# A change to a kernel

A Trainium2 kernel in Tile for eight cores. Each change is traced through the code before it is run; then its result is given, and at the end why.

## The inputs

From the reference program:

~~~python
D_MODEL = 2048
BATCH = 1
SEQ = 256
DEPTH = 1
CHUNK = 64
EPS = 1e-6
NEG_INF = -1e30
GMLP_BLOCK = 128
GMLP_GROUPS = 8
GMLP_WIDTH = 1024
GMLP_GROUP_DIM = GMLP_WIDTH // GMLP_GROUPS
ATT_HEADS = 16
ATT_HEAD_DIM = 64
ATT_WIDTH = ATT_HEADS * ATT_HEAD_DIM
LEFT_CHUNKS = 8
BAND = LEFT_CHUNKS + 1
MAX_REL = 256
N_BRANCH = 2
IN_COLS = 2 * GMLP_WIDTH + 3 * ATT_WIDTH + N_BRANCH * D_MODEL
N_GROUPS = 4
EXPERTS_PER_GROUP = 8
TOP_K = 2
D_EXPERT = 512
N_MOD = 6
kernel_name = 'hybrid_gmlp_bandattn_hmoe_adaln'
_drawn_inputs = setup_float32
def setup_float32(seed: int = 0) -> dict:
    key = jax.random.key(0)
    ks = jax.random.split(key, 24)
    f32 = jnp.float32
    L, D = DEPTH, D_MODEL
    def nrm(k, shape, scale):
        return jax.random.normal(k, shape, f32) * scale
    return {
        'x': nrm(ks[0], (BATCH, SEQ, D), 1.0),
        'c': nrm(ks[1], (BATCH, D), 1.0),
        'ada_w': nrm(ks[2], (L, D, N_MOD * D), 0.5 * D ** -0.5),
        'ada_b': nrm(ks[3], (L, N_MOD * D), 0.02),
        'norm1_g': 1.0 + nrm(ks[4], (L, D), 0.1),
        'w_in': nrm(ks[5], (L, D, IN_COLS), D ** -0.5),
        'gmlp_ln_g': 1.0 + nrm(ks[6], (L, GMLP_WIDTH), 0.1),
        'gmlp_ln_b': nrm(ks[7], (L, GMLP_WIDTH), 0.02),
        'gmlp_w_s': nrm(ks[8], (L, GMLP_GROUPS, GMLP_BLOCK, GMLP_BLOCK), GMLP_BLOCK ** -0.5),
        'gmlp_b_s': 1.0 + nrm(ks[9], (L, GMLP_GROUPS, GMLP_BLOCK), 0.1),
        'rel_bias': nrm(ks[10], (L, ATT_HEADS, 2 * MAX_REL + 1), 0.5),
        'w_branch_a': nrm(ks[11], (L, GMLP_WIDTH, D), GMLP_WIDTH ** -0.5),
        'w_branch_b': nrm(ks[12], (L, ATT_WIDTH, D), ATT_WIDTH ** -0.5),
        'w_out': nrm(ks[13], (L, D, D), D ** -0.5),
        'norm2_g': 1.0 + nrm(ks[14], (L, D), 0.1),
        'w_group': nrm(ks[15], (L, D, N_GROUPS), D ** -0.5),
        'w_expert': nrm(ks[16], (L, N_GROUPS, D, EXPERTS_PER_GROUP), D ** -0.5),
        'w1': nrm(ks[17], (L, N_GROUPS, EXPERTS_PER_GROUP, D, D_EXPERT), D ** -0.5),
        'w3': nrm(ks[18], (L, N_GROUPS, EXPERTS_PER_GROUP, D, D_EXPERT), D ** -0.5),
        'w2': nrm(ks[19], (L, N_GROUPS, EXPERTS_PER_GROUP, D_EXPERT, D), D_EXPERT ** -0.5),
        'final_g': 1.0 + nrm(ks[20], (D,), 0.1),
    }
def setup_float32(seed=0):
    import zlib
    import numpy as np
    out = dict(_drawn_inputs(seed))
    spreads = {}
    factors = {'ada_b': 2.756,
     'gmlp_ln_g': 4.019,
     'gmlp_ln_b': 30.306,
     'gmlp_b_s': 4.245,
     'rel_bias': 3.328}
    for name, (base, spread) in spreads.items():
        noise = np.random.default_rng([zlib.crc32(name.encode()), seed]).standard_normal(out[name].shape)
        drawn = base * np.exp(spread * noise) if base else spread * noise
        out[name] = jnp.asarray(drawn.astype(out[name].dtype))
    for name, factor in factors.items():
        out[name] = (out[name] * factor).astype(out[name].dtype)
    return out
def setup_inputs():
    return {k: jnp.asarray(v).astype(jnp.bfloat16) for k, v in setup_float32(0).items()}
~~~

## The kernel

This version passes the check below. Parts that the changes do not touch are left out, as marked.

~~~python
import contextlib
import concourse.bass as bass
from concourse import mybir
from concourse.masks import make_identity
from concourse.replica_groups import CoreAddress, get_dma_mask_from_physical, logical_to_physical_core_id
G = [list(range(8))]
F32 = mybir.dt.float32
BF = mybir.dt.bfloat16
ALU = mybir.AluOpType
AF = mybir.ActivationFunctionType
AX = mybir.AxisListType
EPS = 1e-6
DEPTH = 3
BUFS = 24
CAP = 128
WIN = 80
NEG = -1e30
def input_shard_spec():
    ax = ("core_a", "core_b", "hbm")
    pair = ("core_a", "core_b")
    return {
        "x": (None, "hbm", None),
        "norm2_g": (None, ax),
        "gmlp_ln_g": (None, pair),
        "gmlp_ln_b": (None, pair),
# ... lines 26 to 38 left out
class Stream:
    def __init__(self, tc, pool, bufs):
        self.tc, self.nc, self.pool, self.bufs = tc, tc.nc, pool, bufs
        self.srcs, self.tiles, self.used, self.gone, self.dmas = [], [], 0, set(), []
    def load(self, dst, src, depth=DEPTH):
        d = self.nc.sync.dma_start(out=dst, in_=src)
        if len(self.dmas) >= depth:
            self.tc.add_manual_dep(d.ins, self.dmas[-depth].ins.name, mybir.DependencyInfo(mybir.DependencyClass.Sync, mybir.DependencyReason.DATA), reason="queue depth")
        self.dmas.append(d)
    def add(self, shape, src, cut=1):
        self.srcs.append((shape, src, cut))
        return len(self.srcs) - 1
    def pump(self):
        while len(self.tiles) < len(self.srcs) and len(self.tiles) < self.used + self.bufs:
            shape, src, cut = self.srcs[len(self.tiles)]
            t = self.pool.tile(shape, BF, name=f"w{len(self.tiles)}", tag="w")
            n = shape[1] // cut
            for i in range(cut):
                if len(shape) == 4 and i:
                    for k in (0, 2):
                        self.load(t[:, i, k:k + 2], src[:, i, k:k + 2], DEPTH + 2)
                elif len(shape) == 4:
                    self.load(t[:, i], src[:, i], DEPTH + 1)
                else:
                    sl = slice(i * n, (i + 1) * n)
                    self.load(t[:, sl], src[:, sl])
            self.tiles.append(t)
    def get(self, i):
        assert i < len(self.tiles), (i, len(self.tiles))
        return self.tiles[i]
    def done(self, i):
        self.gone.add(i)
        while self.used in self.gone:
            self.used += 1
        self.pump()
def kernel(tc, ins, outs):
    nc = tc.nc
    out = outs[0]
    pid = nc.sync.partition_id()
    pv = nc.vector.partition_id()
    V, A, P_, GP = nc.vector, nc.scalar, nc.tensor, nc.gpsimd
    ET = mybir.EngineType
    with contextlib.ExitStack() as st:
        wpool = st.enter_context(tc.tile_pool(name="w", bufs=BUFS))
        sb = st.enter_context(tc.tile_pool(name="sb", bufs=1))
        ps = st.enter_context(tc.tile_pool(name="ps", bufs=8, space=bass.MemoryType.PSUM))
        st.enter_context(tc.manual_schedule(engines={ET.SP, ET.PE, ET.DVE, ET.Activation}))
        def T(shape, dt=F32, name=None, bufs=1, tag=None):
            return sb.tile(shape, dt, name=name, tag=tag or name, bufs=bufs)
        def PS(shape, dt=F32, name="p"):
            return ps.tile(shape, dt, name=name, tag="ps")
        def xchg(dst, src, name, rearrange=None):
            with tc.collective(replica_groups=G, shared_outs=[dst], sems=1, stream=name) as cc:
                (recv,) = cc.sems
                kw = {"rearrange": "R p S f -> S p R f"} if rearrange else {"repeat": "R p f -> S p R f"}
                cc.remote_dma_broadcast_einops(dst, src, remote_sem=recv, **kw)
                cc.wait_inc(recv, 16, acquire=[dst])
        PIECES = [range(i, i + 2) for i in (2, 0, 4, 6)]
        def spread(dst, src, name):
            with tc.collective(replica_groups=G, shared_outs=[dst[:]], sems=4, stream=name) as cc:
                sems = cc.sems
                for arm in tc.SwitchCoreId([ET.Pool], n=128):
                    me = arm.logical % 8
                    phys = [logical_to_physical_core_id(arm.logical - me + i, arm.node_id_4) for i in range(8)]
                    for recv, slots in zip(sems, PIECES):
                        taken, moves = 0, []
                        for i in slots:
                            r = (me // 2 ^ (3, 2, 1, 0)[i // 2]) * 2 + i % 2
                            reach = get_dma_mask_from_physical(phys[me], phys[r]) & ~taken
                            n = 4 if slots[0] < 4 else 8
                            free = [e for e in range(16) if reach >> e & 1][:n]
                            assert len(free) == n
                            mask = sum(1 << e for e in free)
                            taken |= mask
                            a = CoreAddress.from_physical(phys[r])
                            moves.append(bass.RemoteDMATransfer(dma_engine_mask=mask, srcs=[src[:, i]],
                                                                dsts=[bass.Dst(dst[:, r ^ me], rid=a.rid, pnc=a.pnc, write_sem=recv.sem)]))
                        cc.remote_dma_fused(moves)
                for recv, q, n in zip(sems, (4, 6, 2, 0), (8, 8, 16, 16)):
                    cc.wait_inc(recv, n, acquire=[dst[:, q:q + 2]])
        def swap(dst, src, name):
            with tc.collective(replica_groups=G, shared_outs=[dst], sems=1, stream=name) as cc:
                (recv,) = cc.sems
                for arm in tc.SwitchCoreId([ET.Pool], n=128):
                    me = arm.logical % 8
                    here, there = (logical_to_physical_core_id(arm.logical - me + i, arm.node_id_4) for i in (me, me ^ 1))
                    a = CoreAddress.from_physical(there)
                    mask = get_dma_mask_from_physical(here, there)
                    assert mask == 0xffff
                    cc.remote_dma_fused([bass.RemoteDMATransfer(dma_engine_mask=mask, srcs=[src], dsts=[bass.Dst(dst, rid=a.rid, pnc=a.pnc, write_sem=recv.sem)])])
                cc.wait_inc(recv, 16, acquire=[dst])
        def blocks(p):
            b = p // 2
            b1 = p // 4 * 2 + (b + 1) % 2
            return [(b1 + 2) % 4, (b + 2) % 4, b1, b]
        ws = Stream(tc, wpool, BUFS)
        x, ada, win = ins["x"], ins["ada_w"], ins["w_in"]
        xt = T([128, 2, 2048], BF, "xt", tag="b8", bufs=3)
        ws.load(xt[:, 0, :], x[0])
        def adat(part):
            c = bass.ds(pid * 256 + part * 2048, 256)
            return [ws.add([128, 8, 256], ada[0, h * 1024:(h + 1) * 1024, c].rearrange("(k p) f -> p k f", p=128)) for h in range(2)]
        odd = pid % 2
        def wcol(base, step):
            c = bass.ds((pid // 2) * 256 + base + odd * step, 256)
            return [ws.add([128, 8, 256], win[0, h * 1024:(h + 1) * 1024, c].rearrange("(k p) f -> p k f", p=128)) for h in range(2)]
        adaA = [adat(i) for i in range(2)]
        wv, wq, wk = wcol(1024, 3072), wcol(0, 2048), wcol(3072, 0)
        wgt = [ws.add([128, 8, 256], win[0, h * 1024:(h + 1) * 1024, bass.ds(pid * 256 + b, 256)].rearrange("(k p) f -> p k f", p=128))
               for b in (5120, 7168) for h in range(2)]
        wa = ws.add([128, 8, 256], ins["w_branch_a"][0].rearrange("(k p) f -> p k f", p=128))
        wb = ws.add([128, 8, 256], ins["w_branch_b"][0].rearrange("(k p) f -> p k f", p=128))
        wo = [ws.add([128, 8, 256], ins["w_out"][0, h * 1024:(h + 1) * 1024, :].rearrange("(k p) f -> p k f", p=128)) for h in range(2)]
        adaB = [adat(i) for i in range(2, 5)]
        adaC = [adat(5)]
        W1, W3, W2 = {}, {}, {}
        pblk = blocks(pid)
        def expert(d, name, g):
            if name != "w2":
                d[g] = [ws.add([128, 4, 512], ins[name][0, g, 0, h * 512:(h + 1) * 512, :].rearrange("(k p) f -> p k f", p=128)) for h in range(4)]
            else:
                d[g] = []
                for j in range(4):
                    cols = ins[name][0, g, 0, :, bass.ds(pblk[j] * 512, 512)]
                    if g == 3 and j == 3:
                        d[g].append(ws.add([128, 2, 4, 256], cols.rearrange("(k p) (c f) -> p c k f", p=128, c=2), 2))
                    else:
                        d[g].append(ws.add([128, 4, 512], cols.rearrange("(k p) f -> p k f", p=128), 2 if g == 3 and j == 2 else 1))
        for g in range(4):
            expert(W1, "w1", g)
            if g:
                expert(W2, "w2", g - 1)
            expert(W3, "w3", g)
        expert(W2, "w2", 3)
        ws.pump()
        rows = T([116, 128], BF, "rows")
        crow = T([16, 128], BF, "crow")
        A.dma_start(out=crow[:], in_=ins["c"][0].rearrange("(n f) -> n f", f=128))
        A.dma_start(out=rows[0:96, :], in_=ins["ada_b"][0].rearrange("(n f) -> n f", f=128))
        A.dma_start(out=rows[96:112, :], in_=ins["norm1_g"][0].rearrange("(n f) -> n f", f=128))
        A.dma_start(out=rows[112:114, :], in_=ins["norm2_g"][0].rearrange("(n f) -> n f", f=128))
        idf = T([128, 128], F32, "idf")
        make_identity(nc, idf[:])
        mhalf = T([128, 2], F32, "mhalf")
        GP.memset(mhalf[:], -0.5)
        one1 = T([128, 1], F32, "one1")
        V.memset(one1[:], 1.0)
        epsc = T([128, 1], F32, "epsc")
        V.memset(epsc[:], EPS)
        wsrc = T([128, 512], BF, "wsrc")
        V.memset(wsrc[:], 0.0)
        onesb = T([128, 128], BF, "onesb")
        V.memset(onesb[:], 1.0)
        eights = T([128, 128], BF, "eights")
        V.memset(eights[:], 640.0 / WIN)
        fives = T([128, 128], BF, "fives")
        V.memset(fives[:], 640.0 / CAP)
        onesf = T([128, 128], F32, "onesf")
        V.memset(onesf[:], 1.0)
        aT = [T([128, 4, 128], BF, f"aT{g}") for g in range(4)]
        for t in aT:
            V.memset(t[:], 0.0)
        S4 = T([64, 2, 4, 128], BF, "S4", tag="t2")
        V.memset(S4[:], 0.0)
        GP.affine_select(out=S4[:], in_=S4[:], compare_op=ALU.not_equal, fill=1.0, base=0, pattern=[[-128, 2], [1, 4], [-1, 128]], channel_multiplier=4)
        idb = T([128, 128], BF, "idb")
        V.tensor_copy(idb[:], idf[:])
        dum = T([128, 1], F32, "dum")
        A.activation(dum[:], one1[:], AF.Gelu)
        def rsqrt(dst, src):
            GP.tensor_tensor(out=dst, in0=src, in1=mhalf[:], op=ALU.pow)
        def warm(n):
            p = PS([128, 512], F32, "warm")
            for _ in range(n):
                P_.matmul(p[:], lhsT=wsrc[:, 0:128], rhs=wsrc[:], start=True, stop=True)
        pcT = PS([128, 16], BF, "pcT")
        P_.transpose(pcT[:], crow[:], idb[0:16, 0:16])
        th = T([128, 16], F32, "th")
        A.activation(th[:], pcT[:], AF.Tanh, scale=0.5)
        ch = T([128, 16], F32, "ch")
        V.tensor_scalar(ch[:], pcT[:], 0.5, None, op0=ALU.mult)
        cs = T([128, 16], BF, "cs")
        V.scalar_tensor_tensor(cs[:], in0=th[:], scalar=1.0, in1=ch[:], op0=ALU.add, op1=ALU.mult)
        rp = PS([128, 116], BF, "rp")
        P_.transpose(rp[:], rows[:], idb[0:116, 0:116])
        vecs = T([128, 116], F32, "vecs")
        V.tensor_copy(vecs[:, 0:114], rp[:, 0:114])
        abo = T([128, 6, 1, 2], F32, "abo")
        V.tensor_copy(abo[:], vecs[:, 0:96].rearrange("p (a s t) -> p a s t", a=6, s=8)[:, :, bass.ds(pv, 1), :])
        swap(xt[:, 1, :], xt[:, 0, :], "x")
        ss = T([128, 3], F32, "ss")
        scr = T([128, 2048], BF, "scr", tag="b4", bufs=4)
        scr1 = T([128, 1024], BF, "scr1", tag="b4", bufs=4)
        scr2 = T([128, 256], BF, "scr2")
        rin = T([128, 2], F32, "rin")
        rstd1 = T([128, 2], F32, "rstd1")
        xn = T([128, 2, 2048], BF, "xn", tag="b8", bufs=3)
        xo = T([128, 2, 256], BF, "xo")
        A.activation(scr[:], xt[:, 0, :], AF.Square, accum_out=ss[:, 0:1])
        A.activation(scr[:, 0:1024], xt[:, 1, 0:1024], AF.Square, accum_out=ss[:, 1:2])
        for tt in range(2):
            place = bass.ds(1 - pv % 2 if tt else pv % 2, 1)
            if tt:
                V.scalar_tensor_tensor(scr1[:], in0=xt[:, 1, 1024:], scalar=1.0, in1=xt[:, 1, 1024:], op0=ALU.mult, op1=ALU.mult, accum_out=ss[:, 2:3])
                V.tensor_tensor(out=ss[:, 1:2], in0=ss[:, 1:2], in1=ss[:, 2:3], op=ALU.add)
            V.tensor_scalar(rin[:, tt:tt + 1], ss[:, tt:tt + 1], 1.0 / 2048, EPS, op0=ALU.mult, op1=ALU.add)
            GP.tensor_tensor(out=rstd1[:, tt:tt + 1], in0=rin[:, tt:tt + 1], in1=mhalf[:, 0:1], op=ALU.pow)
            V.tensor_scalar(xn[:, place, :], xt[:, tt:tt + 1, :], rstd1[:, tt:tt + 1], None, op0=ALU.mult)
            V.tensor_copy(xo[:, place, :], xt[:, tt:tt + 1, bass.ds(pv * 256, 256)])
        def modulate(p, tiles, i, h):
            w = ws.get(tiles[i][h])
            for dt in range(2):
                for k in range(8):
                    P_.matmul(p[:, i, dt:dt + 1], lhsT=w[:, k, dt * 128:(dt + 1) * 128], rhs=cs[:, h * 8 + k:h * 8 + k + 1],
                              start=i == h == dt == k == 0, stop=i == len(tiles) - 1 and h == dt == 1 and k == 7)
            ws.done(tiles[i][h])
        def own(p, m0, name):
            n = p.shape[1]
            m = T([128, 2 * n], F32, name)
            V.tensor_tensor(out=m[:].rearrange("p (a t) -> p a t", t=2), in0=p[:], in1=abo[:, m0:m0 + n, 0, :], op=ALU.add)
            return m
        psA = PS([128, 2, 2], F32, "psA")
        hT0 = T([128, 16, 256], BF, "hT0", tag="b8", bufs=3)
        def xposes(q):
            tp = PS([128, 4, 256], BF, "tp")
            for j in range(4):
                for tt in range(2):
                    k = q * 4 + j
                    P_.transpose(tp[:, j, tt * 128:(tt + 1) * 128], xn[:, tt, k * 128:(k + 1) * 128], idb[:])
            if q % 2:
                A.copy(hT0[:, q * 4:q * 4 + 4, :], tp[:])
            else:
                V.tensor_copy(hT0[:, q * 4:q * 4 + 4, :], tp[:])
        modulate(psA, adaA, 0, 0)
        modulate(psA, adaA, 0, 1)
        modulate(psA, adaA, 1, 0)
        modulate(psA, adaA, 1, 1)
        mAs = own(psA, 0, "mAs")
        mAr = T([128, 8, 4], F32, "mAr")
        xchg(mAr[:], mAs[:], "modA")
        for q in range(4):
            xposes(q)
        wsp = T([64, 2, 2, 128], BF, "wsp")
        GP.dma_start(out=wsp[:], in_=ins["gmlp_w_s"][0].rearrange("g (p e) s -> p g e s", e=2))
        brow = T([1, 4, 256], BF, "brow")
        for i, src in enumerate((ins["gmlp_ln_g"][:, :], ins["gmlp_ln_b"][:, :], ins["gmlp_b_s"][0].rearrange("g t -> (g t)").unsqueeze(0), ins["final_g"][:].unsqueeze(0))):
            GP.dma_start(out=brow[:, i, :], in_=src)
        H = T([128, 4, 256], BF, "H", tag="s1")
        H32 = T([32, 4, 352], BF, "H32", tag="s5")
        rb = ins["rel_bias"][0, 0:4, :]
        GP.dma_start(out=H32[:], in_=bass.AP(rb.tensor, rb.offset + 129, [[1, 32], [513, 4], [1, 352]]))
        alt = T([128, 2, 8], F32, "alt")
        GP.memset(alt[:], 0.0)
        GP.memset(alt[:, 0, 0:8:2], 1.0)
        GP.memset(alt[:, 1, 1:8:2], 1.0)
        bitc = T([128, 6, 8], F32, "bitc")
        GP.memset(bitc[:], 0.0)
        for b in range(3):
            for i, v in ((b, 1.0), (3 + b, -1.0)):
                GP.memset(bitc[:, i, :].rearrange("p (h c l) -> p h c l", c=2, l=1 << b)[:, :, 1], v)
        J = T([128, 128], BF, "J")
        GP.memset(J[:], 0.0)
        GP.affine_select(out=J[:], in_=J[:], compare_op=ALU.not_equal, fill=1.0, base=-127, pattern=[[1, 128]], channel_multiplier=1)
        U = T([128, 128], BF, "U")
        GP.memset(U[:], 1.0)
        GP.affine_select(out=U[:], in_=U[:], compare_op=ALU.is_gt, fill=0.0, base=0, pattern=[[1, 128]], channel_multiplier=-1)
        iot = T([128, 128], BF, "iot")
        GP.iota(iot[:], pattern=[[1, 128]], base=1, channel_multiplier=0, allow_small_or_imprecise_dtypes=True)
        ball = T([128, 4, 256], BF, "ball")
        for i in range(2):
            p = PS([128, 512], F32, "pbr")
            P_.matmul(p[:], lhsT=onesb[0:1, :], rhs=brow[:, 2 * i:2 * i + 2, :], start=True, stop=True)
            A.copy(ball[:, 2 * i:2 * i + 2, :], p[:].rearrange("p (a b) -> p a b", a=2))
        lng, lnb, fgb = ball[:, 0, :], ball[:, 1, :], ball[:, 3, :]
        bsb = ball[:, 2, :].rearrange("p (g t) -> p g t", g=2)
        for i in range(2):
            p = PS([128, 2, 256], F32, "pH")
            for b in range(4):
                P_.matmul(p[32 * b:32 * b + 32], lhsT=idb[0:32, 0:32], rhs=H32[:, 2 * i:2 * i + 2, 32 * b:32 * b + 256], start=True, stop=True, tile_position=(0, 32 * b))
            A.copy(H[:, 2 * i:2 * i + 2, :], p[:])
        warm(5)
        mA = T([128, 32], F32, "mA")
        V.tensor_copy(mA[:].rearrange("p (a r t) -> p r a t", a=2, r=8), mAr[:].rearrange("p r (a t) -> p r a t", a=2))
        A1 = T([128, 16], F32, "A1")
        V.scalar_tensor_tensor(A1[:], in0=mA[:, 16:32], scalar=1.0, in1=vecs[:, 96:112], op0=ALU.add, op1=ALU.mult)
        hT = T([128, 16, 256], BF, "hT", tag="b8", bufs=3)
        for k in range(16):
            if k % 4 == 3:
                A.activation(hT[:, k, :], hT0[:, k, :], AF.Identity, bias=mA[:, k:k + 1], scale=A1[:, k:k + 1])
            else:
                V.tensor_scalar(hT[:, k, :], hT0[:, k, :], A1[:, k:k + 1], mA[:, k:k + 1], op0=ALU.mult, op1=ALU.add)
        role = T([128, 2, 1], F32, "role")
        V.tensor_copy(role[:], alt[:, :, bass.ds(pv, 1)])
        isg, isa = role[:, 0], role[:, 1]
        bits = T([128, 6, 1], F32, "bits")
        V.tensor_copy(bits[:], bitc[:, :, bass.ds(pv, 1)])
        vblk = blocks(pv)
        def tokmajor(w, tt):
            p = PS([128, 256], F32, "ptm")
            for k in range(16):
                P_.matmul(p[:], lhsT=hT[:, k, tt * 128:(tt + 1) * 128], rhs=ws.get(w[k // 8])[:, k % 8, :], start=k == 0, stop=k == 15)
            return p
        def chmajor(w, hf):
            p = PS([128, 256], F32, "pcm")
            for k in range(16):
                P_.matmul(p[:], lhsT=ws.get(w[k // 8])[:, k % 8, hf * 128:(hf + 1) * 128], rhs=hT[:, k, :], start=k == 0, stop=k == 15)
            return p
        def gone(w):
            for i in w:
                ws.done(i)
        vg = T([128, 2, 256], F32, "vg", tag="s2")
        vb = T([128, 2, 256], BF, "vb")
        lst = T([128, 2, 2], F32, "lst")
        for tt in range(2):
            p = tokmajor(wv, tt)
            A.activation(vg[:, tt, :], p[:], AF.Gelu, accum_out=lst[:, tt, 0:1])
            V.tensor_copy(vb[:, tt, :], p[:])
            V.scalar_tensor_tensor(scr2[:], in0=vg[:, tt, :], scalar=1.0, in1=vg[:, tt, :], op0=ALU.mult, op1=ALU.mult, accum_out=lst[:, tt, 1:2])
        gone(wv)
        V.tensor_scalar(lst[:], lst[:], isg, None, op0=ALU.mult)
        lsr = T([128, 8, 4], F32, "lsr")
        xchg(lsr[:], lst[:].rearrange("p a b -> p (a b)"), "ln")
        V.memset(H[0:64, :, 0:64], NEG)
        qT = T([128, 2, 256], BF, "qT")
        kT = T([128, 2, 256], BF, "kT")
        ug = T([128, 2, 256], F32, "ug", tag="s3")
        for hf in range(2):
            p = chmajor(wq, hf)
            A.activation(ug[:, hf, :], p[:], AF.Gelu)
            V.tensor_scalar(qT[:, hf, :], p[:], 0.125, None, op0=ALU.mult)
        gone(wq)
        A.activation(dum[:], one1[:], AF.Exp)
        nmx = T([128, 4, 2], F32, "nmx")
        sme = T([128, 4, 2], F32, "sme")
        pex = T([128, 4, 384], BF, "pex")
        prb = T([128, 4, 384], BF, "prb")
        pT = T([128, 4, 3, 128], BF, "pT")
        tg = T([128, 4, 256], F32, "tg", tag="b4", bufs=4)
        QS = ((0, slice(0, 128)), (1, slice(128, 384)))
        def scores(h):
            hs = slice(h % 2 * 64, h % 2 * 64 + 64)
            sc = PS([128, 384], F32, "sc")
            for i, (q, kk, off) in enumerate(((0, 0, 0), (1, 0, 1), (1, 1, 0))):
                reg = sc[:, i * 128:(i + 1) * 128]
                P_.matmul(reg, lhsT=H[:, h, off * 128:(off + 1) * 128], rhs=J[:], start=True, stop=False)
                P_.matmul(reg, lhsT=qT[hs, h // 2, q * 128:(q + 1) * 128], rhs=kT[hs, h // 2, kk * 128:(kk + 1) * 128], start=False, stop=True)
            for qt, sl in QS:
                V.tensor_reduce(out=nmx[:, h, qt:qt + 1], in_=sc[:, sl], axis=AX.X, op=ALU.max, negate=True)
            for qt, sl in QS:
                A.activation(pex[:, h, sl], sc[:, sl], AF.Exp, bias=nmx[:, h, qt:qt + 1], accum_out=sme[:, h, qt:qt + 1])
        def probs(h):
            V.reciprocal(sme[:, h, :], sme[:, h, :])
            for qt, sl in QS:
                V.tensor_scalar(prb[:, h, sl], pex[:, h, sl], sme[:, h, qt:qt + 1], None, op0=ALU.mult)
        def turn(h):
            tpp = PS([128, 3, 128], BF, "tpp")
            for i in range(3):
                P_.transpose(tpp[:, i, :], prb[:, h, i * 128:(i + 1) * 128], idb[:])
            A.copy(pT[:, h], tpp[:])
        def gate(gi, dt):
            p = PS([128, 256], F32, "pg")
            for k in range(16):
                P_.matmul(p[:], lhsT=ws.get(wgt[gi * 2 + k // 8])[:, k % 8, dt * 128:(dt + 1) * 128], rhs=hT[:, k, :], start=k == 0, stop=k == 15)
            return p
        def values(hf):
            p = PS([128, 256], F32, "py")
            for h in (2 * hf, 2 * hf + 1):
                hs = slice(h % 2 * 64, h % 2 * 64 + 64)
                vs = slice(h * 64, h * 64 + 64)
                P_.matmul(p[hs, 0:128], lhsT=vb[:, 0, vs], rhs=pT[:, h, 0, :], start=True, stop=True)
                P_.matmul(p[hs, 128:256], lhsT=vb[:, 0, vs], rhs=pT[:, h, 1, :], start=True, stop=False)
                P_.matmul(p[hs, 128:256], lhsT=vb[:, 1, vs], rhs=pT[:, h, 2, :], start=False, stop=True)
            return p
# ... lines 412 to 418 left out
        V.tensor_reduce(out=ls[:].rearrange("p a b -> p (a b)"), in_=lsr[:].rearrange("p r f -> p f r"), axis=AX.X, op=ALU.add)
        V.tensor_scalar(ls[:], ls[:], 1.0 / 1024, None, op0=ALU.mult)
        mu2 = T([128, 2], F32, "mu2")
        V.tensor_tensor(out=mu2[:], in0=ls[:, :, 0], in1=ls[:, :, 0], op=ALU.mult)
# ... lines 423 to 441 left out
        WT = T([128, 2, 128], BF, "WT")
        wtp = PS([128, 2, 2, 64], BF, "wtp")
        for g in range(2):
            for e in range(2):
                P_.transpose(wtp[:, g, e, :], wsp[:, g, e, :], idb[0:64, 0:64])
        V.tensor_copy(WT[:].rearrange("p g (t e) -> p g e t", e=2), wtp[:])
        V.memset(WT[64:128, :, 0:64], 0.0)
# ... lines 449 to 466 left out
            V.scalar_tensor_tensor(yy[:, g, :], in0=py[:], scalar=isa, in1=yt[:, g, :], op0=ALU.mult, op1=ALU.add)
            yr.append(T([128, 8, 256], BF, f"yr{g}", tag="b4", bufs=4))
            xchg(yr[g][:], yy[:, g, :], f"yy{g}")
        for dt in range(2):
            A.activation(tg[:, dt, :], pga[dt][:], AF.Tanh, scale=0.5)
        Wg = T([64, 4, 4], BF, "Wg")
        GP.dma_start(out=Wg[:], in_=ins["w_group"][0].rearrange("(p e) f -> p e f", e=4))
        We = T([64, 4, 4, 8], BF, "We")
        for g in range(4):
            GP.dma_start(out=We[:, g], in_=ins["w_expert"][0, g].rearrange("(p e) f -> p e f", e=4))
        for dt in range(2):
            p = gate(1, dt)
            A.activation(tg[:, 2 + dt, :], p[:], AF.Tanh, scale=0.5)
        ws.done(wgt[2])
        ws.done(wgt[3])
        pwr = PS([128, 2, 36], F32, "pwr")
        for dt in range(2):
            for c, w in ((slice(0, 4), Wg[:]), (slice(4, 36), We[:].rearrange("p g e f -> p e g f"))):
                for e in range(4):
                    P_.matmul(pwr[:, dt, c], lhsT=S4[:, dt, e, :], rhs=w[:, e], start=e == 0, stop=e == 3)
        Wr = T([128, 2, 36], BF, "Wr")
        A.copy(Wr[:], pwr[:])
        warm(9)
        def branch(w, which, dt):
            p = PS([128, 256], F32, "pb")
            for i in range(8):
                hf, j = i // 4, i % 4
                k = j * 2 + hf
                P_.matmul(p[:], lhsT=w[:, k, dt * 128:(dt + 1) * 128], rhs=yr[hf][:, j * 2 + which, :], start=i == 0, stop=i == 7)
            return p
        t1 = T([128, 2, 256], F32, "t1")
        t2 = T([128, 2, 256], F32, "t2", tag="t2")
        pre = T([128, 512], BF, "pre")
        for dt in range(2):
            p = branch(ws.get(wb), 1, dt)
            V.scalar_tensor_tensor(t1[:, dt, :], in0=tg[:, 2 + dt, :], scalar=1.0, in1=p[:], op0=ALU.add, op1=ALU.mult)
        ws.done(wb)
        for dt in range(2):
            p = branch(ws.get(wa), 0, dt)
            V.scalar_tensor_tensor(t2[:, dt, :], in0=tg[:, dt, :], scalar=1.0, in1=p[:], op0=ALU.add, op1=ALU.mult)
            V.tensor_tensor(out=pre[:, dt * 256:(dt + 1) * 256], in0=t1[:, dt, :], in1=t2[:, dt, :], op=ALU.add)
        ws.done(wa)
        prer = T([128, 8, 512], BF, "prer", tag="b8", bufs=3)
        xchg(prer[:], pre[:], "pre")
        xoT = T([128, 2, 256], F32, "xoT")
        pxo = PS([128, 2, 256], BF, "pxo")
        for dt in range(2):
            for tt in range(2):
                P_.transpose(pxo[:, dt, tt * 128:(tt + 1) * 128], xo[:, tt, dt * 128:(dt + 1) * 128], idb[:])
        V.tensor_copy(xoT[:], pxo[:])
        psB = PS([128, 3, 2], F32, "psB")
        for i in range(3):
            for h in range(2):
                modulate(psB, adaB, i, h)
        mB = own(psB, 2, "mB")
        def wout(dt):
            p = PS([128, 256], F32, "po")
            for k in range(16):
                P_.matmul(p[:], lhsT=ws.get(wo[k // 8])[:, k % 8, dt * 128:(dt + 1) * 128],
                          rhs=prer[:, k // 2, (k % 2) * 256:(k % 2) * 256 + 256], start=k == 0, stop=k == 15)
            return p
        po = [wout(dt) for dt in range(2)]
        ws.done(wo[0])
        ws.done(wo[1])
        g1h = T([128, 2], F32, "g1h")
        V.tensor_scalar(g1h[:], mB[:, 0:2], 0.5, None, op0=ALU.mult)
        A2 = T([128, 2], F32, "A2")
        V.scalar_tensor_tensor(A2[:], in0=mB[:, 4:6], scalar=1.0, in1=vecs[:, 112:114], op0=ALU.add, op1=ALU.mult)
        WrA = T([128, 2, 36], BF, "WrA")
        for dt in range(2):
            V.tensor_scalar(WrA[:, dt, :], Wr[:, dt, :], A2[:, dt:dt + 1], None, op0=ALU.mult)
        lgs = T([128, 75], F32, "lgs")
        x2T = T([128, 2, 256], F32, "x2T", tag="s4")
        x2b = T([128, 2, 256], BF, "x2b")
        sq = T([128, 2, 256], BF, "sq", tag="vb")
        for dt in range(2):
            V.scalar_tensor_tensor(x2T[:, dt, :], in0=po[dt][:], scalar=g1h[:, dt:dt + 1], in1=xoT[:, dt, :], op0=ALU.mult, op1=ALU.add)
            A.copy(x2b[:, dt, :], x2T[:, dt, :])
            V.tensor_tensor(out=sq[:, dt, :], in0=x2T[:, dt, :], in1=x2T[:, dt, :], op=ALU.mult)
        s2b = T([128, 2], BF, "s2b")
        V.tensor_copy(s2b[:], mB[:, 2:4])
        pc = PS([36, 1], F32, "pc")
        for dt in range(2):
            P_.matmul(pc[:], lhsT=Wr[:, dt, :], rhs=s2b[:, dt:dt + 1], start=dt == 0, stop=dt == 1)
        V.memset(lgs[:, 74:75], 0.0)
        V.tensor_copy(lgs[0:36, 74:75], pc[:])
        pl = PS([128, 2, 37], F32, "pl")
        for tt in range(2):
            for dt in range(2):
                P_.matmul(pl[:, tt, 0:36], lhsT=x2b[:, dt, tt * 128:(tt + 1) * 128], rhs=WrA[:, dt, :], start=dt == 0, stop=dt == 1)
            for dt in range(2):
                P_.matmul(pl[:, tt, 36:37], lhsT=sq[:, dt, tt * 128:(tt + 1) * 128], rhs=onesb[:, 0:1], start=dt == 0, stop=dt == 1)
        V.tensor_copy(lgs[:, 0:74], pl[:].rearrange("p a b -> p (a b)"))
        lgr = T([128, 8, 75], F32, "lgr", tag="s5")
        xchg(lgr[:], lgs[:], "lg")
        px2 = PS([128, 2, 256], F32, "px2")
        for tt in range(2):
            for dt in range(2):
                P_.transpose(px2[:, tt, dt * 128:(dt + 1) * 128], x2T[:, dt, tt * 128:(tt + 1) * 128], idf[:])
        x2 = T([128, 2, 256], F32, "x2")
        A.copy(x2[:], px2[:])
        A.activation(dum[:], one1[:], AF.Exp)
        psC = PS([128, 1, 2], F32, "psC")
        for h in range(2):
            modulate(psC, adaC, 0, h)
        mCs = own(psC, 5, "mCs")
        mCr = T([128, 8, 2], F32, "mCr")
        xchg(mCr[:], mCs[:], "mC")
        warm(16)
        lg = T([128, 75], F32, "lg")
        V.tensor_reduce(out=lg[:], in_=lgr[:].rearrange("p r f -> p f r"), axis=AX.X, op=ALU.add)
        lgv = lg[:, 0:74].rearrange("p (t f) -> p t f", t=2)
        rin2 = T([128, 2], F32, "rin2")
        V.tensor_scalar(rin2[:], lgv[:, :, 36], 1.0 / 2048, EPS, op0=ALU.mult, op1=ALU.add)
        rstd2 = T([128, 2], F32, "rstd2")
        rsqrt(rstd2[:], rin2[:])
        cdg = T([36, 36], F32, "cdg")
        V.tensor_scalar(cdg[:], idf[0:36, 0:36], lg[0:36, 74:75], None, op0=ALU.mult)
        pC36 = PS([128, 36], F32, "pC36")
        P_.matmul(pC36[:], lhsT=onesf[0:36, :], rhs=cdg[:], start=True, stop=True)
        warm(8)
        L = T([128, 2, 36], F32, "L")
        xs = T([128, 2, 256], BF, "xs")
        for tt in range(2):
            V.scalar_tensor_tensor(L[:, tt, :], in0=lgv[:, tt, 0:36], scalar=rstd2[:, tt:tt + 1], in1=pC36[:], op0=ALU.mult, op1=ALU.add)
            A.activation(xs[:, tt, :], x2[:, tt, :], AF.Copy, scale=rstd2[:, tt:tt + 1])
        gmx = T([128, 2, 1], F32, "gmx")
        V.tensor_reduce(out=gmx[:], in_=L[:, :, 0:4], axis=AX.X, op=ALU.max)
        pen = T([128, 2, 4], F32, "pen")
        V.tensor_tensor(out=pen[:], in0=L[:, :, 0:4], in1=gmx[:].to_broadcast([128, 2, 4]), op=ALU.is_ge)
        V.tensor_scalar(pen[:], pen[:], 1.0, 1e30, op0=ALU.subtract, op1=ALU.mult)
        em = T([128, 2, 4, 8], F32, "em")
        V.tensor_tensor(out=em[:], in0=L[:, :, 4:36].rearrange("p t (g e) -> p t g e", g=4), in1=pen[:].unsqueeze(3).to_broadcast([128, 2, 4, 8]), op=ALU.add)
        top = T([128, 2, 8], F32, "top")
        emf = em[:].rearrange("p t g e -> p t (g e)")
# ... lines 602 to 604 left out
        V.tensor_tensor(out=sel[:], in0=emf, in1=top[:, :, 1:2].to_broadcast([128, 2, 32]), op=ALU.is_ge)
# ... lines 606 to 624 left out
        V.tensor_reduce(out=posm[:].rearrange("p (t e) -> p t e", t=2), in_=pos4[:].rearrange("p t g e -> p t e g"), axis=AX.X, op=ALU.max)
# ... lines 626 to 634 left out
        for hf in range(2):
            for dt in range(2):
# ... lines 637 to 640 left out
                if dt:
                    A.activation(xd[:, hf * 4:hf * 4 + 4, dt, :], p[:], AF.Identity, bias=mB[:, 2 + dt:3 + dt], scale=A2[:, dt:dt + 1])
                else:
                    V.tensor_scalar(xd[:, hf * 4:hf * 4 + 4, dt, :], p[:], A2[:, dt:dt + 1], mB[:, 2 + dt:3 + dt], op0=ALU.mult, op1=ALU.add)
        warm(13)
        XT = T([128, 8, 256], BF, "XT", tag="b4", bufs=4)
        xchg(XT[:], xd[:].rearrange("p s a b -> p s (a b)"), "xd", True)
        def gate2():
            mC = T([128, 16], F32, "mC", bufs=2)
            V.tensor_copy(mC[:], mCr[:].rearrange("p r f -> p (r f)"))
            return mC
        def combine(name):
            E = T([128, 2, 36], F32, "E" + name)
# ... lines 654 to 665 left out
            cmf = T([128, 2, 4, 1], F32, "cmf" + name)
            V.tensor_copy(cmf[:], cmb[:].rearrange("p t (g e) -> p t g e", g=4)[:, :, :, bass.ds(pv, 1)])
            return cmf
        def spill():
            room = [T([128, 2, 2048], BF, f"room{i}", tag="b8", bufs=3) for i in range(3)]
            def W(i, n):
                return room[i // 2][:, i % 2, :].rearrange("p (a b) -> p a b", a=n)
            wi = 0
            mC = gate2()
            g2o = T([128, 2], F32, "g2o")
            V.tensor_copy(g2o[:], mC[:, bass.ds(pv * 2, 2)])
            g2 = T([128, 256], F32, "g2b")
            p = PS([128, 256], F32, "pg2")
# ... lines 679 to 689 left out
            for half in range(2):
# ... lines 691 to 696 left out
                for hf in range(2):
                    for dt in range(2):
                        p = PS([128, 4, 128], F32, "pd2")
                        for tt in range(2):
                            P_.matmul(p[:].rearrange("p a b -> p (a b)"), lhsT=xs[:, tt, dt * 128:(dt + 1) * 128],
                                      rhs=Pm2[:, tt, hf * 4:hf * 4 + 4, :].rearrange("p a b -> p (a b)"), start=tt == 0, stop=tt == 1)
                        V.tensor_scalar(xd2[:, hf * 4:hf * 4 + 4, dt, :], p[:], A2[:, dt:dt + 1], mB[:, 2 + dt:3 + dt], op0=ALU.mult, op1=ALU.add)
                XT2 = W(2, 8)
                xchg(XT2, xd2.rearrange("p s a b -> p s (a b)"), f"xd2{half}", True)
                V.tensor_copy(Po2[:], Pm2[:, :, bass.ds(pv, 1), :])
                pcw2 = PS([128, 4], F32, "pcw2")
                for tt in range(2):
# ... lines 709 to 711 left out
                for q in range(2):
                    tp2 = PS([128, 4, 2, 128], BF, "tp3")
                    for r in range(4):
                        for tt in range(2):
                            P_.transpose(tp2[:, r, tt, :], Pm2[:, tt, q * 4 + r, :], idb[:])
                    V.tensor_copy(PT2[:, q * 4:q * 4 + 4], tp2[:])
                Y2 = [PS([128, 512], F32, f"Z{n}") for n in range(4)]
                for g in range(4):
                    pu2 = []
                    for w in ("w1", "w3"):
                        p = PS([128, 512], F32, "up2")
                        for h in range(4):
                            t = W(4 + wi % 2, 4)
                            wi += 1
                            GP.dma_start(out=t, in_=ins[w][0, g, 0, h * 512:(h + 1) * 512, :].rearrange("(k p) f -> p k f", p=128))
                            for j in range(4):
                                k = h * 4 + j
# ... lines 729 to 735 left out
                    for j in range(4):
                        P_.transpose(tpa[:, j, :], act2[:, j * 128:(j + 1) * 128], idb[:])
                    aT2 = prb[:].rearrange("p a b -> p (a b)")[:, 0:512].rearrange("p (k f) -> p k f", k=4)
                    V.tensor_copy(aT2, tpa[:])
                    for k in range(4):
                        t = W(4 + wi % 2, 1)[:, 0, :]
                        wi += 1
                        GP.dma_start(out=t, in_=ins["w2"][0, g, 0, k * 128:(k + 1) * 128, :])
                        for n in range(4):
                            P_.matmul(Y2[n][:], lhsT=aT2[:, k, :], rhs=t[:, n * 512:(n + 1) * 512], start=g == 0 and k == 0, stop=g == 3 and k == 3)
# ... lines 746 to 757 left out
        owned = T([128, 4], F32, "owned")
        V.tensor_scalar(owned[:].unsqueeze(2), pn[:, 0:32].rearrange("p (g e) -> p g e", g=4)[:, :, bass.ds(pv, 1)], WIN / 640.0, None, op0=ALU.mult)
        keep = T([128, 1], F32, "keep")
        V.memset(keep[:], 1.0)
# ... lines 762 to 774 left out
        Po = T([128, 2, 1, 128], BF, "Po")
        V.tensor_copy(Po[:], Pm[:, :, bass.ds(pv, 1), :])
        PoC = T([128, 2, 4, 128], BF, "PoC", tag="s1")
        for tt in range(2):
# ... lines 779 to 792 left out
        def slotweights():
            pcw = PS([128, 4, 128], F32, "pcw")
            for tt in range(2):
                P_.matmul(pcw[:], lhsT=onesb[:], rhs=PoC[:, tt], start=tt == 0, stop=tt == 1)
            cwB = T([128, 4, 128], F32, "cwB", tag="s2")
            V.tensor_copy(cwB[:], pcw[:])
            return cwB
        YC = ((0, 512), (512, 512), (1024, 512), (1536, 256), (1792, 256))
        Y = [PS([128, n], F32, f"Y{c}") for c, n in YC]
        for g in range(4):
            first = nc.values_load(nums[0:1, g - 1:g], engines=(ET.PE, ET.DVE), min_val=0, max_val=CAP - WIN) if g else 0
            win = bass.ds(first, WIN)
            def up(wt, name):
                p = PS([128, 4, WIN], F32, name)
                for k in range(16):
                    for f in range(4):
                        P_.matmul(p[:, f, :], lhsT=ws.get(wt[k // 4])[:, k % 4, f * 128:(f + 1) * 128],
                                  rhs=XT[:, k // 2, bass.ds(first + (k % 2) * 128, WIN)], start=k == 0 and f == 0, stop=k == 15 and f == 3)
                    if k % 4 == 3:
                        ws.done(wt[k // 4])
                return p
# ... lines 814 to 816 left out
            if g == 0:
                cwB = slotweights()
                PT = T([128, 8, 2, 128], BF, "PT", tag="b4", bufs=4)
                for q in range(2):
                    tp2 = PS([128, 4, 2, 128], BF, "tp2")
                    for r in range(4):
                        for tt in range(2):
                            P_.transpose(tp2[:, r, tt, :], Pq[:, tt, q * 4 + r, :], idb[:])
                    V.tensor_copy(PT[:, q * 4:q * 4 + 4], tp2[:])
            V.tensor_tensor(out=sa[:], in0=sa[:], in1=cwB[:, g:g + 1, win].to_broadcast([128, 4, WIN]), op=ALU.mult)
# ... lines 827 to 834 left out
            if g == 1:
# ... lines 836 to 838 left out
                for j, b in enumerate(vblk):
                    V.tensor_copy(mCb[:, 4 * j:4 * j + 4], mC[:, bass.ds(b * 4, 4)])
                for n in range(4):
                    p = PS([128, 512], F32, "pg2")
                    for i in range(4):
                        P_.matmul(p[:, i * 128:(i + 1) * 128], lhsT=mCb[:, n * 4 + i:n * 4 + i + 1].to_broadcast([128, 128]), rhs=idb[:], start=True, stop=True)
                    A.copy(g2f[:, n * 512:(n + 1) * 512], p[:])
                x2h = [T([128, 2, 256], BF, f"x2h{i}", tag=("yy", "vn")[i]) for i in range(2)]
# ... lines 847 to 853 left out
        PZ = [PS([128, 256], F32, "pz") for tt in range(2)]
        for i, (y, (c, n)) in enumerate(zip(Y, YC)):
            if i == 0:
                for tt in range(2):
                    for j, h in enumerate(x2h):
                        P_.matmul(PZ[tt][:], lhsT=idb[:], rhs=h[:, tt, :], start=j == 0, stop=False)
            w = ws.get(W2[3][min(i, 3)])
            for k in range(4):
# ... lines 862 to 874 left out
        HALF = (slice(0, 128), slice(128, 256))
        with tc.collective(replica_groups=G, shared_outs=[finr[:], fsr[:]], sems=5, stream="fin") as cc:
            sems = cc.sems
            def send(dst, src, sem):
                cc.remote_dma_broadcast_einops(dst, src, remote_sem=sem, repeat="R p f -> S p R f")
# ... lines 880 to 898 left out
        def norm(tt):
            V.tensor_reduce(out=sf[:, tt, 0:1], in_=fsr[:, tt].rearrange("p r f -> p f r"), axis=AX.X, op=ALU.add)
            A.activation(sf[:, tt, 1:2], sf[:, tt, 0:1], AF.Sqrt, scale=1.0 / 2048, bias=epsc[:])
        norm(0)
        for tt in range(2):
            V.reciprocal(sf[:, tt, 1:2], sf[:, tt, 1:2])
            A.activation(ot[:, tt, 7:8], finr[:, tt, 7:8], AF.Copy, scale=sf[:, tt, 1:2])
            for c0, c1, c2, eng in ((0, 4, 4, nc.sync), (4, 7, 8, A)) if tt else ((0, 2, 2, nc.sync), (2, 4, 4, nc.sync), (4, 7, 8, A)):
                V.tensor_scalar(ot[:, tt, c0:c1], finr[:, tt, c0:c1], sf[:, tt, 1:2], None, op0=ALU.mult)
                eng.dma_start(out=out[0, tt * 128:tt * 128 + 128, c0 * 256:c2 * 256], in_=ot[:, tt, c0:c2].rearrange("p r f -> p (r f)"))
# ... lines 909 to 911 left out
~~~

## The check

Each version is built for the chip and then run in the instruction-level simulator with its race detector on. The run must end, and the outputs must be finite and agree with the reference within bounds. A version can fail by a data race, a semaphore race, a deadlock, NaN or inf, wrong values, a read of memory that it has not written, or a refusal by the build. The simulator fills memory that was never written with NaN and refuses most reads of bytes that still belong to an earlier tile. Tile gives a tile its slot at its first write; tiles of one tag take their slots in the order in which the code first writes them, while other ready work may be reordered; a deadlock over slots is found when the kernel is built.

## Change 1, to the kernel above

~~~diff
--- before.py
+++ after.py
@@ -135,6 +135,8 @@
         x, ada, win = ins["x"], ins["ada_w"], ins["w_in"]
         xt = T([128, 2, 2048], BF, "xt", tag="b8", bufs=3)
         ws.load(xt[:, 0, :], x[0])
+        rows = T([30, 128], BF, "rows")
+        nc.sync.dma_start(out=rows[0:12, :].rearrange("(a t) f -> a t f", t=2), in_=ins["ada_b"][0].rearrange("(a n f) -> a n f", a=6, f=128)[:, bass.ds(pid * 2, 2), :])
         def adat(part):
             c = bass.ds(pid * 256 + part * 2048, 256)
             return [ws.add([128, 8, 256], ada[0, h * 1024:(h + 1) * 1024, c].rearrange("(k p) f -> p k f", p=128)) for h in range(2)]
@@ -171,12 +173,10 @@
             expert(W3, "w3", g)
         expert(W2, "w2", 3)
         ws.pump()
-        rows = T([116, 128], BF, "rows")
         crow = T([16, 128], BF, "crow")
         A.dma_start(out=crow[:], in_=ins["c"][0].rearrange("(n f) -> n f", f=128))
-        A.dma_start(out=rows[0:96, :], in_=ins["ada_b"][0].rearrange("(n f) -> n f", f=128))
-        A.dma_start(out=rows[96:112, :], in_=ins["norm1_g"][0].rearrange("(n f) -> n f", f=128))
-        A.dma_start(out=rows[112:114, :], in_=ins["norm2_g"][0].rearrange("(n f) -> n f", f=128))
+        A.dma_start(out=rows[12:28, :], in_=ins["norm1_g"][0].rearrange("(n f) -> n f", f=128))
+        A.dma_start(out=rows[28:30, :], in_=ins["norm2_g"][0].rearrange("(n f) -> n f", f=128))
         idf = T([128, 128], F32, "idf")
         make_identity(nc, idf[:])
         mhalf = T([128, 2], F32, "mhalf")
@@ -219,12 +219,11 @@
         V.tensor_scalar(ch[:], pcT[:], 0.5, None, op0=ALU.mult)
         cs = T([128, 16], BF, "cs")
         V.scalar_tensor_tensor(cs[:], in0=th[:], scalar=1.0, in1=ch[:], op0=ALU.add, op1=ALU.mult)
-        rp = PS([128, 116], BF, "rp")
-        P_.transpose(rp[:], rows[:], idb[0:116, 0:116])
-        vecs = T([128, 116], F32, "vecs")
-        V.tensor_copy(vecs[:, 0:114], rp[:, 0:114])
-        abo = T([128, 6, 1, 2], F32, "abo")
-        V.tensor_copy(abo[:], vecs[:, 0:96].rearrange("p (a s t) -> p a s t", a=6, s=8)[:, :, bass.ds(pv, 1), :])
+        rp = PS([128, 30], BF, "rp")
+        P_.transpose(rp[:], rows[:], idb[0:30, 0:30])
+        vecs = T([128, 30], F32, "vecs")
+        V.tensor_copy(vecs[:], rp[:])
+        abo = vecs[:, 0:12].rearrange("p (a t) -> p a t", t=2)
         swap(xt[:, 1, :], xt[:, 0, :], "x")
         ss = T([128, 3], F32, "ss")
         scr = T([128, 2048], BF, "scr", tag="b4", bufs=4)
@@ -255,7 +254,7 @@
         def own(p, m0, name):
             n = p.shape[1]
             m = T([128, 2 * n], F32, name)
-            V.tensor_tensor(out=m[:].rearrange("p (a t) -> p a t", t=2), in0=p[:], in1=abo[:, m0:m0 + n, 0, :], op=ALU.add)
+            V.tensor_tensor(out=m[:].rearrange("p (a t) -> p a t", t=2), in0=p[:], in1=abo[:, m0:m0 + n, :], op=ALU.add)
             return m
         psA = PS([128, 2, 2], F32, "psA")
         hT0 = T([128, 16, 256], BF, "hT0", tag="b8", bufs=3)
@@ -320,7 +319,7 @@
         mA = T([128, 32], F32, "mA")
         V.tensor_copy(mA[:].rearrange("p (a r t) -> p r a t", a=2, r=8), mAr[:].rearrange("p r (a t) -> p r a t", a=2))
         A1 = T([128, 16], F32, "A1")
-        V.scalar_tensor_tensor(A1[:], in0=mA[:, 16:32], scalar=1.0, in1=vecs[:, 96:112], op0=ALU.add, op1=ALU.mult)
+        V.scalar_tensor_tensor(A1[:], in0=mA[:, 16:32], scalar=1.0, in1=vecs[:, 12:28], op0=ALU.add, op1=ALU.mult)
         hT = T([128, 16, 256], BF, "hT", tag="b8", bufs=3)
         for k in range(16):
             if k % 4 == 3:
@@ -531,7 +530,7 @@
         g1h = T([128, 2], F32, "g1h")
         V.tensor_scalar(g1h[:], mB[:, 0:2], 0.5, None, op0=ALU.mult)
         A2 = T([128, 2], F32, "A2")
-        V.scalar_tensor_tensor(A2[:], in0=mB[:, 4:6], scalar=1.0, in1=vecs[:, 112:114], op0=ALU.add, op1=ALU.mult)
+        V.scalar_tensor_tensor(A2[:], in0=mB[:, 4:6], scalar=1.0, in1=vecs[:, 28:30], op0=ALU.add, op1=ALU.mult)
         WrA = T([128, 2, 36], BF, "WrA")
         for dt in range(2):
             V.tensor_scalar(WrA[:, dt, :], Wr[:, dt, :], A2[:, dt:dt + 1], None, op0=ALU.mult)
~~~

### Trace

1. Hunks in order.
 - (a) `rows` becomes `[30, 128]` and is first written by `nc.sync.dma_start(out=rows[0:12, :].rearrange("(a t) f -> a t f", t=2), ...)`, placed after the `xt` load and before any weight load.
 - (b) The 116-row tile and its three Activation loads go; two Activation loads remain, into `rows[12:28]` and `rows[28:30]`.
 - (c) `rp` and `vecs` shrink to 30 columns, the tile `abo` and its `pv` slice go, and `abo` becomes a view of `vecs[:, 0:12]`.
 - (d) `own` indexes that view with three indices.
 - (e) `A1` reads `vecs[:, 12:28]`.
 - (f) `A2` reads `vecs[:, 28:30]`.
 - No semaphore written by hand or collective changes.

2. Hunk (a), source. `ada_b[0]` has 6 × 2048 = 12288 elements, and `"(a n f) -> a n f", a=6, f=128` gives n = 16. `bass.ds(pid * 2, 2)` starts at 0 on core 0, 6 on core 3 and 14 on core 7, where it ends at 16. No core leaves the tensor. The removed load viewed the same tensor as 96 rows of 128, so it is whole on every core. `pid` comes from `nc.sync.partition_id()` and the DMA is on `nc.sync`, so the register belongs to the issuing engine.

3. Values wanted. Row `a*2 + t` should hold `ada_b[a*2048 + (pid*2 + t)*128 + f]`. Before, `abo[:, a, 0, t]` was column `a*16 + s*2 + t` of `vecs` with s = `pv`, which is element `(a*16 + pv*2 + t)*128 + f`. For core 3, a = 5, t = 1 both give row 87 of the 96. The index algebra agrees, provided that the twelve rows reach twelve partitions.

4. Hunk (a), destination. The question is where the DMA puts those rows. `rows[0:12, :]` has partition as dim 0 and 128 elements along each partition. The rearranged view has dims a: count 6, step 2 rows; t: count 2, step 1 row; f: count 128, step 1. The middle dim is not the leading one, and it steps a whole partition. The Trainium skill, on the DMA engines page, warns about exactly this kind of SBUF-side pattern: it builds and runs, but the partition is taken from dim 0 alone and later steps are applied inside that partition's row. Only a destination walked through a DGE shape register is named as exempt; here the register supplies the source offset, and the destination is static.

5. By that rule, trip by trip:
 - a = 0, t = 0: partition 0, bytes 0 to 255. Correct.
 - a = 0, t = 1: still partition 0, one row of 128 bf16 further, bytes 256 to 511. This is past the end of the 256-byte row, where partition 1 was meant.
 - a = 3, t = 1: partition 6, bytes 256 to 511, instead of partition 7.
 - a = 5, t = 1: partition 10, bytes 256 to 511, instead of partition 11.
 
 Partitions 1, 3, 5, 7, 9 and 11 of `rows` receive nothing, and six stray runs land beyond the tile's row.

6. Could the view be harmless because a and t are adjacent? Folding `[2 rows, 6], [1 row, 2]` gives `[1 row, 12]`, a legal pattern with dim 0 alone stepping partitions. Nothing printed performs that fold: the view is passed with the same three dims as the source, `[6, 2, 128]`, and the source cannot be folded into `[12, 128]`, since its a step is 2048 and its t step 128. Each side could still be folded separately when lowered. The lines do not settle that, so it remains the chance on the other side.

7. Hunk (b). `rows[12:28]` gets 16 rows of `norm1_g` (2048 / 128). `rows[28:30]` gets two rows of `norm2_g`, whose shard over the three axes is 2048 / 8 = 256 elements per core. Both are plain dim-0 patterns. Together with the intended 0:12 they cover all 30 partitions, so under the fold every byte is written. The three DMAs on two queues write disjoint partitions, and the transpose depends on all three through the tile `rows`.

8. The new SP neighbour. `nc.sync.dma_start` bypasses `ws.load`, so it does not enter `self.dmas`; the depth dependencies still count the same weight loads. It carries no wait on a later instruction: `rows` has its own tag and is fresh, so no slot cycle can form. The removed Activation load takes no needed wait away.

9. Hunk (c), readers. `P_.transpose(rp[:], rows[:], idb[0:30, 0:30])` reads partitions 0 to 29, bytes 0 to 255, under the name `rows`. Output `[128, 30]` BF takes 60 bytes of one bank; 30 is even and unit step, which meets the paired 2-byte slots described on the PSUM page. `V.tensor_copy(vecs[:], rp[:])` now copies every column, where formerly the two unwritten rows stopped short of the copy. In the case of step 5, rows 1, 3, ..., 11 are read by this transpose without having been written, and columns 1, 3, ..., 11 of `rp` would carry the fill.

10. Hunk (d). `abo[:, m0:m0 + n, :]` is `[128, 2, 2]` for `psA`, `[128, 3, 2]` at m0 = 2, `[128, 1, 2]` at m0 = 5. The last ends at 6, in bounds. One PSUM input and one SBUF input is legal for VectorE. Column 1 feeds the t = 1 half of `mAs`, and `xchg(mAr[:], mAs[:], "modA")` sends `mAs` to every core.

11. Hunks (e) and (f). Sixteen columns 12:28 match `mA[:, 16:32]`, and two columns 28:30 match `mB[:, 4:6]`. Both sit where hunk (b) places norm1 and norm2. Storage shrinks, so no sum is owed.

12. Weighing. Indices, shapes, queues and later readers hold. The one fault candidate is the split-partition DMA destination. If the documented addressing applies, it is met on every schedule, first as six partitions of `rows` read by the transpose unwritten, with six runs written outside the tile; NaN and wrong modulation come only after that. A separate fold of the destination to `[1 row, 12]` would let the version through, and a refusal by the build is a smaller possibility. The forecast is a read of never-written memory, with moderate confidence.

Verdict before the run: it reads memory that it has not written, or goes out of bounds (chance of passing: 42 in 100).

### Result

The version read memory that it had not written, or went out of bounds.

~~~text
concourse.bass_interp.WorkerFailure: Worker process crashed during simulation: 1 (exit code 1), 2 (exit code 1), 3 (exit code 1), 5 (exit code 1), 7 (exit code 1), 8 (exit code 1)
Worker 1 raised ValueError: rows_111: access pattern [[256, 6], [1, 256]] at element offset 0, with 2-byte elements, spans bytes [0, 512) of each partition, counted from the tensor's first byte there, but the tensor's bytes there are [0, 256). On trn2 a run past the end does not wrap into the next partition: it lands on whatever is allocated after the tensor in the same one. Keep the access inside the tensor, or allocate one tensor that covers the whole range
(The other workers' errors are in this exception's `raised`, and on stderr.)
~~~

## Trying a fix

Steps 4 and 5 found this fault. The message's `[[256, 6], [1, 256]]` is the `rows[0:12]` destination in elements: t and f were folded together, not a and t. Its bytes [0, 512) exceed the row's [0, 256). A repair needs only dim 0 to step partitions, once per t.

~~~diff
--- before.py
+++ after.py
@@ -137,5 +137,6 @@
         ws.load(xt[:, 0, :], x[0])
         rows = T([30, 128], BF, "rows")
-        nc.sync.dma_start(out=rows[0:12, :].rearrange("(a t) f -> a t f", t=2), in_=ins["ada_b"][0].rearrange("(a n f) -> a n f", a=6, f=128)[:, bass.ds(pid * 2, 2), :])
+        for t in range(2):
+            nc.sync.dma_start(out=rows[t * 6:t * 6 + 6, :].unsqueeze(1), in_=ins["ada_b"][0].rearrange("(a n f) -> a n f", a=6, f=128)[:, bass.ds(pid * 2 + t, 1), :])
         def adat(part):
             c = bass.ds(pid * 256 + part * 2048, 256)
@@ -224,5 +225,5 @@
         vecs = T([128, 30], F32, "vecs")
         V.tensor_copy(vecs[:], rp[:])
-        abo = vecs[:, 0:12].rearrange("p (a t) -> p a t", t=2)
+        abo = vecs[:, 0:12].rearrange("p (t a) -> p a t", t=2)
         swap(xt[:, 1, :], xt[:, 0, :], "x")
         ss = T([128, 3], F32, "ss")
~~~

Each load writes six whole rows, with partitions stepped by dim 0 and a middle dim of count 1. The two loads cover 0:6 and 6:12, so the transpose finds all 30 partitions written. Row `t*6 + a` becomes column `t*6 + a`, which the new view of `abo` reads as (a, t). The largest source index is 14 + 1 = 15, in bounds. The new risks are one more SP load and the handling of the count-1 dim; both look small. Chance of passing: 88 in 100.

The patched version passed the check.

The pass confirms that the two six-row loads stay inside `rows`, that the transpose meets no unwritten row and that the new view of `abo` gives values within bounds. It cures the fault and adds no order. It gives up the single load: SP now issues two. The source slice, the destination and the view were tested only together, and the patched version was not run on a chip.

## Why change 1 failed

The deciding rule is in the message and in the Trainium skill's DMA rules: an SBUF side takes its partition from dim 0 alone, and a run past the row's end does not wrap into the next partition. Before the change, each load into `rows` stepped partitions with dim 0 only. The fault is not one of the simulator alone: by the skill's trn2 measurement such data lands in unrelated SBUF bytes. This kernel itself was not run on a chip.

The trace in hindsight. The verdict's class was right, and steps 4 and 5 decided it. Step 12 is false where it says the fault is met "first as six partitions of `rows` read by the transpose unwritten": the DMA's own access past the row is refused before any transpose. Its closing forecast, "a read of never-written memory", is false for the same reason: what was reported is the out-of-bounds half of the verdict. The kernel before the change also passed although its transpose read rows 114 and 115 of `rows` unwritten, since `V.tensor_copy(vecs[:, 0:114], rp[:, 0:114])` left their columns behind; such a read by the transpose was thus not refused in itself. The result settles the doubt of step 6: a and t did not fold into twelve partitions. The unwritten rows of step 9 are the same fault's sequel and were not reached; the patched version writes all twelve. The deciding steps rested on no left-out line.

To carry over. When a change regroups rows in a DMA, check that on the SBUF side only dim 0 steps partitions, unless that side is a destination walked through a DGE shape register; a split such as `"(a t) f -> a t f"` on a tile's partitions, with t above 1, runs past the row instead of moving to the next partition.
